# A change to a kernel

A Trainium2 kernel in Tile. Each change is traced through the code before it is run; then its result is given, and at the end why.

## The inputs

From the reference program:

~~~python
D_MODEL = 1024
BATCH = 1
SEQ = 256
DEPTH = 2
GRID_W = 64
CTX_LEN = 256
EPS = 1e-6
ROPE_BASE = 10000.0
A_HEADS = 8
A_KV_HEADS = 2
A_HEAD_DIM = 64
A_WINDOW = 128
A_BLOCK = 128
A_Q = A_HEADS * A_HEAD_DIM
A_KV = A_KV_HEADS * A_HEAD_DIM
A_OUT = A_Q
B_HEADS = 8
B_Q_RANK = 256
B_KV_RANK = 128
B_NOPE_DIM = 64
B_ROPE_DIM = 32
B_V_DIM = 64
B_QBLOCK = 128
B_OUT = B_HEADS * B_V_DIM
C_HEADS = 4
C_KEY_DIM = 64
C_VAL_DIM = 128
C_GATE_RANK = 16
C_GATE_TAU = 16.0
C_CHUNK = 64
C_QK = C_HEADS * C_KEY_DIM
C_V = C_HEADS * C_VAL_DIM
C_OUT = C_V
FFN_DIM = 2816
CONV_W = 3
IN_DIM = A_Q + 2 * A_KV + B_Q_RANK + B_KV_RANK + B_ROPE_DIM + 2 * C_QK + 2 * C_V + 2 * C_GATE_RANK + 3 * D_MODEL
kernel_name = 'hybrid_dit_gqa_mla_gla_convffn'
_drawn_inputs = setup_inputs
def setup_inputs(seed: int = 0) -> dict:
    key = jax.random.key(seed)
    ks = jax.random.split(key, 28)
    L, D = DEPTH, D_MODEL
    def nrm(k, shape, scale):
        return jax.random.normal(k, shape, jnp.float32) * scale
    def gain(k, shape):
        return 1.0 + 0.1 * jax.random.normal(k, shape, jnp.float32)
    return {
        'x': nrm(ks[0], (BATCH, SEQ, D), 1.0),
        'c': nrm(ks[1], (BATCH, D), 1.0),
        'ctx': nrm(ks[2], (BATCH, CTX_LEN, D), 1.0),
        'c_ctx': nrm(ks[3], (D,), 1.0),
        'w_mod': nrm(ks[4], (L, D, 6 * D), 0.5 * D ** -0.5),
        'b_mod': nrm(ks[5], (L, 6 * D), 0.02),
        'norm_mix': gain(ks[6], (L, D)),
        'norm_ffn': gain(ks[7], (L, D)),
        'w_in': nrm(ks[8], (L, D, IN_DIM), D ** -0.5),
        'a_sink': nrm(ks[9], (L, A_HEADS), 0.5),
        'b_q_norm': gain(ks[10], (L, B_Q_RANK)),
        'b_kv_norm': gain(ks[11], (L, B_KV_RANK)),
        'b_w_uq': nrm(ks[12], (L, B_Q_RANK, B_HEADS * (B_NOPE_DIM + B_ROPE_DIM)), B_Q_RANK ** -0.5),
        'b_w_ukv': nrm(ks[13], (L, B_KV_RANK, B_HEADS * (B_NOPE_DIM + B_V_DIM)), B_KV_RANK ** -0.5),
        'c_w_gate': nrm(ks[14], (L, 2, C_GATE_RANK, C_QK), C_GATE_RANK ** -0.5),
        'c_b_gate': nrm(ks[15], (L, 2, C_QK), 0.02),
        'c_head_norm': gain(ks[16], (L, C_V)),
        'w_br_a': nrm(ks[17], (L, A_OUT, D), A_OUT ** -0.5),
        'w_br_b': nrm(ks[18], (L, B_OUT, D), B_OUT ** -0.5),
        'w_br_c': nrm(ks[19], (L, C_OUT, D), C_OUT ** -0.5),
        'w_out': nrm(ks[20], (L, D, D), D ** -0.5),
        'w_up': nrm(ks[21], (L, D, 2 * FFN_DIM), D ** -0.5),
        'conv_w': nrm(ks[22], (L, CONV_W, 2 * FFN_DIM), CONV_W ** -0.5),
        'conv_b': nrm(ks[23], (L, 2 * FFN_DIM), 0.02),
        'w_down': nrm(ks[24], (L, FFN_DIM, D), FFN_DIM ** -0.5),
        'final_norm': gain(ks[25], (D,)),
    }
def setup_inputs(seed=0):
    import zlib
    import numpy as np
    out = dict(_drawn_inputs(seed))
    spreads = {}
    factors = {'a_sink': 8.0,
     'b_q_norm': 8.0,
     'b_kv_norm': 8.0,
     'c_b_gate': 8.0,
     'c_head_norm': 3.606,
     'conv_b': 6.784}
    for name, (base, spread) in spreads.items():
        noise = np.random.default_rng([zlib.crc32(name.encode()), seed]).standard_normal(out[name].shape)
        drawn = base * np.exp(spread * noise) if base else spread * noise
        out[name] = __import__('jax').numpy.asarray(drawn.astype(out[name].dtype))
    for name, factor in factors.items():
        out[name] = (out[name] * factor).astype(out[name].dtype)
    return out
~~~

## The kernel

This version passes the check below. Parts that the changes do not touch are left out, as marked.

~~~python
import numpy as np
from contextlib import ExitStack
import concourse.bass as bass
from concourse import mybir
F32 = mybir.dt.float32
F32R = mybir.dt.float32r
I32 = mybir.dt.int32
U32 = mybir.dt.uint32
AF = mybir.ActivationFunctionType
ALU = mybir.AluOpType
AX = mybir.AxisListType
PSUM = bass.MemoryType.PSUM
L = 2
D = 1024
KT = 8
T = 256
NTOK = 512
EPS = 1e-6
FT = 22
GROUPS = [(0, 8), (8, 16), (16, 22)]
PPL = 267
O_BMOD, O_NMIX, O_NFFN, O_BQN, O_BKVN, O_CHN, O_CONVW, O_CONVB, O_CBG, O_SINK, O_FIN = 0, 48, 56, 64, 66, 67, 71, 203, 247, 251, 259
LEVELS = [64, 32, 16, 8, 4, 2, 1]
T_CR, T_BQ, T_BKV, T_AK, T_AQ, T_AV, T_G = 0, 3, 5, 6, 7, 11, 12
C_ID, C_TB, C_PERM, C_SEL, C_END = 0, 128, 384, 512, 514
C_COSA, C_SINA = 0, 256
L_MA, L_LV, L_BM, L_END = 0, 256, 256 + 5 * 32, 257 + 5 * 32
def hybrid(nc, tc, I, out, dbg=None, stop=None):
# ... lines 29 to 31 left out
    V, S, G = nc.vector, nc.scalar, nc.gpsimd
    def dump(name, tile_ap):
        if name in dbg:
            nc.sync.dma_start(dbg[name], tile_ap)
    def pool(name, bufs=1):
        return tc.tile_pool(name=name, bufs=bufs, reuse_waits="tile")
    base = es.enter_context(pool("base"))
    small = es.enter_context(pool("small", 2))
    ps = es.enter_context(tc.tile_pool(name="ps", bufs=3, space=PSUM))
    def psum(tag, w=512):
        return ps.tile([128, 512], F32, tag=tag, name="ps_" + tag, bufs=2)[:, :w]
    alt = [0]
    def pair2(tag=None):
        alt[0] ^= tag is None
        return ps.tile([128, 2, 512], F32, tag=tag or "ts"[alt[0]], name="ps_pair", bufs=1)
    def one(w=512):
        return pair2()[:, 0, :w]
    def wtile(name):
        return small.tile([128, 512], F32, tag="w", name=name, bufs=4)
    cst = base.tile([128, C_END], F32, name="cst")
# ... lines 52 to 54 left out
    pp = base.tile([128, L * PPL], F32, name="pp")
    ones = base.tile([128, 128], F32, name="ones")
    MOD = [base.tile([128, 2, 48], F32, name=f"mod{l}") for l in range(L)]
    AB = [base.tile([128, 2, 2, 2, 8], F32, name=f"ab{l}") for l in range(L)]
    MODH = base.tile([128, 2, 2, 48], F32, name="modh")
    idr = base.tile([128, 128], F32R, name="idr")
    mar = base.tile([128, 2, 128], F32R, name="mar")
    nsink = base.tile([128, L, 8], F32, name="nsink")
    sil = base.tile([128, 2, D], F32, name="sil")
    def load_x():
        r = []
        for k in range(KT):
            t = base.tile([128, NTOK], F32, tag=f"x{k}", name="x")
            nc.sync.dma_start(t, I["xT"][k])
            r.append(t)
        return r
    x = []
    V.memset(ones, 1.0)
    def P(l, o, n=1):
        return pp[:, l * PPL + o:l * PPL + o + n]
    wmb = [8]
    def modcol(mp, l, t, both, tags=("wm", "jk")):
        wm = mp.tile([128, D], F32, tag=tags[0], name="wm", bufs={"wm": wmb[0], "q": 2}.get(tags[0], 1))
        nc.sync.dma_start(wm, I["wmod"][l, t])
        for s in range(2 if both else 1):
            jk = mp.tile([128, D], F32, tag=tags[1], name="jk", bufs=1)
            V.scalar_tensor_tensor(out=jk, in0=wm, scalar=1.0, in1=sil[:, s], op0=ALU.mult, op1=ALU.mult,
                                   accum_out=MOD[l][:, s, t:t + 1])
    def modhalf(mp, l, t):
        def step(i, s, hold):
            c = slice(512 * i, 512 * i + 512)
            if s == 0:
                hold["wm"] = mp.tile([128, 512], F32, tag="wm", name="wm", bufs=2)
                nc.sync.dma_start(hold["wm"], I["wmod"][l, t][:, c])
            wm = hold["wm"]
            jk = mp.tile([128, 512], F32, tag="jk", name="jk", bufs=1) if s == 0 else wm
            V.scalar_tensor_tensor(out=jk, in0=wm, scalar=1.0, in1=sil[:, s, c], op0=ALU.mult, op1=ALU.mult,
                                   accum_out=MODH[:, i, s, t:t + 1])
# ... lines 93 to 96 left out
        return r
    def modsum(l, wh, n=2, halves=False):
        c = slice(8 * wh, 8 * wh + 8)
        b = P(l, O_BMOD + 8 * wh, 8).unsqueeze(1).to_broadcast([128, n, 8])
        dst = MOD[l][:, 0:n, c]
        if halves:
            V.tensor_tensor(out=dst, in0=MODH[:, 0, :, c], in1=MODH[:, 1, :, c], op=ALU.add)
        V.tensor_tensor(out=dst, in0=dst, in1=b, op=ALU.add)
    def ab(l, sub, both=True):
        w = P(l, O_NMIX if sub == 0 else O_NFFN, 8)
        for s in range(2 if both else 1):
            V.scalar_tensor_tensor(out=AB[l][:, sub, s, 0], in0=MOD[l][:, s, 8 * (3 * sub + 1):8 * (3 * sub + 1) + 8],
                                   scalar=1.0, in1=w, op0=ALU.add, op1=ALU.mult)
            V.tensor_copy(AB[l][:, sub, s, 1], MOD[l][:, s, 24 * sub:24 * sub + 8])
    def mcol(l, which, s, j):
        return MOD[l][:, s, 8 * which + j:8 * which + j + 1]
    wn = [0]
    lo_mix = [1, 1, 0]
    def lo_on_pool(a, b, c=0):
        lo_mix[:] = [a, b, c]
    rings = [(es.enter_context(pool("ring")), 4)]
    def open_ring(st, name, n):
        rings.append((st.enter_context(pool(name)), n))
        st.callback(rings.pop)
    def load_w(ap, ncols):
        ring, n = next(r for i, r in enumerate(rings) if wn[0] % sum(c for _, c in rings) < sum(c for _, c in rings[:i + 1]))
        raw = ring.tile([128, 512], F32, tag="raw", name="raw", bufs=n)
        nc.sync.dma_start(raw[:, :ncols], ap)
        hi = ring.tile([128, 512], F32R, tag="whi", name="whi", bufs=n)
        lo = ring.tile([128, 512], F32R, tag="wlo", name="wlo", bufs=n)
        S.copy(hi[:, :ncols], raw[:, :ncols])
        wn[0] += 1
        e = G if lo_mix[2] % lo_mix[1] < lo_mix[0] else V
        lo_mix[2] += 1
        e.tensor_tensor(out=lo[:, :ncols], in0=raw[:, :ncols], in1=hi[:, :ncols].bitcast(F32), op=ALU.subtract)
        return hi, lo
    def mm3(o, ah, al, bh, bl, start, stop):
        mm(o, ah, bh, start=start, stop=False)
        mm(o, ah, bl, start=False, stop=False)
        mm(o, al, bh, start=False, stop=stop)
    def unit(ap, ah, al, w, nk=8, c0=0, p=None, pre=None):
        p = psum("mm", w) if p is None else p
        for k0 in range(0, nk, 4):
            n = min(4, nk - k0)
            hi, lo = pre.pop(0) if pre else load_w(ap[:, 128 * k0:128 * (k0 + n)], 128 * n)
            for kk in range(n):
                k = k0 + kk
                c = slice(kk * 128, kk * 128 + 128)
                mm3(p, hi[:, c], lo[:, c], ah[k][:, c0:c0 + w], al[k][:, c0:c0 + w], k == 0, k == nk - 1)
        return p
    def split(src, hi, lo, eng=None):
        S.copy(hi, src)
        (eng or V).tensor_tensor(out=lo, in0=src, in1=hi.bitcast(F32), op=ALU.subtract)
    def rsqrt(ss, n, inv_n):
        v = small.tile([128, 16], F32, tag="rv", name="rv")[:, :n]
        y = small.tile([128, 16], F32, tag="ry", name="ry")[:, :n]
        t = small.tile([128, 16], F32, tag="rt", name="rt")[:, :n]
# ... lines 154 to 179 left out
        parts = [acc, sq] if len(tiles) == KT else [acc]
        hold = {}
        def sums(hook=None):
            p = psum("o")
            hold["b"] = psum("o", w) if w > T else p[:, T:T + w]
            for a in parts:
                for i in range(nt):
                    mm(p[:, i:i + 1], a[:, i * 128:i * 128 + 128], ones[:, 0:1], start=a is acc and i == 0, stop=a is parts[-1] and i == nt - 1)
            if hook:
                hook()
            r, rk = rsqrt(p[:, :nt], nt, 1.0 / nfeat)
            hold["dg"] = dg = wtile("dg")
            for i in range(nt):
                V.tensor_scalar(out=dg[:, 128 * i:128 * i + 128], in0=ident, scalar1=r[:, i:i + 1], scalar2=rk * scale, op0=ALU.mult, op1=ALU.mult)
        def spread():
            mm(hold["b"], ones, hold["dg"][:, :w], start=True, stop=True)
            return hold["b"]
        return sums, spread
    def rms_bcast(tiles, w, nfeat, c0=0, hook=None):
        sums, spread = rms_steps(tiles, w, nfeat, c0)
        sums(hook)
        return spread()
    Hh = [None] * KT
    Hl = [None] * KT
    def hmod(l, sub, k, streams, rb, new=True):
        if streams[0] == 0 and new:
            Hh[k] = base.tile([128, 512], F32R, tag=f"hh{k}", name="hh")
            Hl[k] = base.tile([128, 512], F32R, tag=f"hl{k}", name="hl")
        tt = wtile("ht")
        for i, s in enumerate(streams):
# ... lines 210 to 215 left out
            V.scalar_tensor_tensor(out=Hl[k][:, c], in0=tt[:, r], scalar=b, in1=Hh[k][:, c].bitcast(F32),
                                   op0=ALU.add, op1=ALU.subtract)
    def norm(l, sub, s, new=True, keep=None):
        sums, spread = rms_steps(x, T, D, T * s)
        hold = []
        def second():
            rb = spread()
            if keep is not None:
                S.copy(keep, rb)
                rb = keep
            hold.append(rb)
        return [sums, second] + [lambda k=k: hmod(l, sub, k, [s], hold[0], new) for k in range(KT)]
    def run(steps, i, plan):
        for _ in range(plan.get(i, 0)):
            if steps:
                steps.pop(0)()
    UNITS = {0: 1, 2: 1, 3: 2, 4: 2, 5: 2, 6: 2}
    UP4 = {1: 1, 4: 1, 5: 3, 6: 3, 7: 2}
    FIRST = {0: 1, 2: 1, 3: 2, 4: 2, 5: 2, 6: 2}
    carried = []
    cbs = []
    def sil_load(mp, s):
        cb = mp.tile([128, D], F32, name=f"cb{s}")
        nc.sync.dma_start(cb, I["cb"][:, s])
        S.activation(sil[:, s], cb, AF.Tanh, scale=0.5)
        S.activation(cb, cb, AF.Copy, scale=0.5)
        cbs.append(cb)
    def constants():
        for s in range(2):
            V.scalar_tensor_tensor(out=sil[:, s], in0=sil[:, s], scalar=1.0, in1=cbs[s], op0=ALU.add, op1=ALU.mult)
        S.copy(idr, ident)
        mst = wtile("mst")
        nc.scalar.dma_start(mst[:, :256], I["lvl"][:, L_MA:L_MA + 256])
        S.copy(mar, mst[:, :256].rearrange("p (a b) -> p a b", a=2))
        for l in range(L):
            S.activation(nsink[:, l], P(l, O_SINK, 8), AF.Copy, scale=-1.0)
    def layer(l):
        last = l == L - 1
        lo_on_pool(0, 1)
        W = T if last else NTOK
        NS = W // T
        win = I["win"]
        st = ExitStack()
        def inunit(t, w, p=None, pre=None):
            return unit(win[l, t], Hh, Hl, w, p=p, pre=pre)
        def inload(t):
            return [load_w(win[l, t][:, 512 * i:512 * i + 512], 512) for i in range(2)]
# ... lines 263 to 266 left out
        NU = len(p7)
        with pool(f"mods{l}") as mp:
            if not last:
                cs = mp.tile([128, 2 * KT], F32, name="cs")
# ... lines 271 to 274 left out
                s32 = mp.tile([128, KT, 32], F32, name="s32")
                th = mp.tile([128, 2 * KT], F32, name="thm")
# ... lines 277 to 281 left out
                def mods_sum(k):
                    wm = mp.tile([128, KT, 256], F32, tag="wm0", name="wm0", bufs=4)
# ... lines 284 to 294 left out
                def mods_turn(k):
                    pc = pm[:, 256 * (k % 2):256 * (k % 2) + 4]
                    row = rows.pop(k)
                    for i in range(2):
                        mm(pc[:, 2 * i:2 * i + 2], row[:, 128 * i:128 * i + 128], sel, start=True, stop=True)
                    o = AB[0][:, 0, :, :, k]
                    S.activation(o[:, :, 0], pc[:, 2:4], AF.Identity, scale=P(0, O_NMIX + k), bias=c1[:, k:k + 1])
                    S.activation(o[:, :, 1], pc[:, 0:2], AF.Identity, bias=P(0, O_BMOD + k))
                rows = {}
                rb = rms_bcast(x, NTOK, D, hook=lambda: mods_sum(0))
                c1 = mp.tile([128, KT], F32, name="c1")
# ... lines 306 to 331 left out
        def slot(i, w, dt=F32, name="xs"):
            if last:
                return slots.tile([128, w], dt, tag=f"s{i}", name=name)
            return base.tile([128, NTOK], dt, tag=f"x{i}", name=name)
# ... lines 336 to 338 left out
        cqh = [yb_.tile([128, W], F32R, name=f"cqh{i}") for i in range(2)]
        cql = [yb_.tile([128, W], F32R, name=f"cql{i}") for i in range(2)]
        ckh = yb_.tile([128, NTOK], F32R, name="ckh")
        ckl = yb_.tile([128, NTOK], F32R, name="ckl")
        cgk = yb_.tile([96, NTOK], F32, name="cgk")
        av_ = yb_.tile([128, 4, 2, 2, 64], F32R, name="av")
        def k_tile(n):
            return yb_.tile([128, 2, NTOK], F32R, tag="kh", name="kh")[:n]
        def l_tile(n):
            return yb_.tile([128, 2, NTOK], F32R, tag="kl", name="kl")[:n]
        def q_tile(n):
            return yb_.tile([128, 2, W], F32R, tag="q", name="q", bufs=2)[:n]
        def ytiles(n):
            return ([yb_.tile([128, W], F32R, tag=f"yh{j}", name=n + "h") for j in range(4)],
                    [yb_.tile([128, W], F32R, tag=f"yl{j}", name=n + "l") for j in range(4)])
        with pool(f"c{l}") as cp:
            qk = [cp.tile([128, 2, NTOK], F32, name=f"qk{t}") for t in range(2)]
            lvm = cp.tile([128, L_END - L_LV], F32, name="lvm")
            smask = wtile("smask")
            wgr = wtile("wgr")
            wg = cp.tile([128, 512], F32R, name="wg")
            cg = cp.tile([128, NTOK], F32R, name="cg")
# ... lines 361 to 372 left out
            t1 = small.tile([128, 256], F32, tag="r1", name="t1", bufs=1)
# ... lines 374 to 380 left out
            scr = [cp.tile([128, W], F32, name=f"scr{j}") for j in range(4)]
            def silu(j, p):
                th = cp.tile([128, W], F32, tag="ths", name="ths", bufs=1)
                S.activation(th, p, AF.Tanh, scale=0.5)
                V.scalar_tensor_tensor(out=scr[j], in0=th, scalar=1.0, in1=p, op0=ALU.add, op1=ALU.mult)
            cv = [slot(tt, 512, name="cv") for tt in range(4)]
            vbanks = []
            def load_c(h, half):
                return [load_w(I["wcv"][l, h, i], 512) for i in (2 * half, 2 * half + 1)]
            def values_c(h, half, tag, ws):
                if half == 0:
                    vbanks[:] = [psum(tag), psum(tag)]
                for b, o in enumerate(vbanks):
                    for k in range(4 * half, 4 * half + 4):
                        wh, wl = (w[:, 256 * (k % 2):256 * (k % 2) + 256] for w in ws[k // 2 % 2])
                        for i in range(2):
                            c = slice(256 * b + 128 * i, 256 * b + 128 * i + 128)
                            mm3(o[:, 256 * i:256 * i + 256], Hh[k][:, c], Hl[k][:, c], wh, wl, k == 0 and i == 0, k == KT - 1 and i == 1)
                    if half:
                        for i in range(2):
                            (V.tensor_copy if h == 0 or i else S.copy)(cv[2 * b + i][:, 256 * h:256 * h + 256], o[:, 256 * i:256 * i + 256])
            def lowrank(t0, n, w, wcol, hi, lo, scale=1.0):
                raw = []
                def project(i, pre):
                    rw = cp.tile([128, NTOK], F32, tag=f"lr{i}", name="lr")[:, :w]
# ... lines 406 to 410 left out
                    def end():
                        rb = spread()
                        for i in range(n):
                            V.scalar_tensor_tensor(out=raw[i], in0=raw[i], scalar=P(l, wcol + i), in1=rb, op0=ALU.mult, op1=ALU.mult)
                            split(raw[i], hi[i], lo[i])
                    late.append(lambda: (sums(), late.append(end)))
                return [(lambda i=i: inload(t0 + i), lambda pre, i=i: project(i, pre)) for i in range(n)]
            def values_a(pre):
                rw = cp.tile([128, NTOK], F32, tag="lr1", name="avr")
                S.copy(rw, inunit(T_AV, NTOK, pre=pre))
                def turn():
                    vt = psum("o")
                    for tt in range(4):
                        nc.tensor.transpose(vt[:, 128 * tt:128 * tt + 128], rw[:, 128 * tt:128 * tt + 128], ident)
                    split(vt.rearrange("p (a h d) -> p a h d", a=4, h=2), av_[:, :, :, 0], av_[:, :, :, 1])
                late.append(turn)
            late = []
            def settle():
                now, late[:] = late[:], []
                for f in now:
                    f()
            ahead = []
            def other():
                now, late[:] = late[:], []
                load, go = others.pop(0)
                go(ahead.pop() if ahead else load())
                if others:
                    ahead.append(others[0][0]())
                for f in now:
                    f()
# ... lines 441 to 448 left out
            lab = [cp.tile([128, 2 * NTOK], F32, tag="ex", name="lab", bufs=3).rearrange("p (a b) -> p a b", a=2) for t in range(2)]
            mn = [cp.tile([128, 2, NTOK], F32, tag=f"atd{t}", name="mn") for t in range(2)]
            bbt = [cp.tile([128, 2 * NTOK], F32, name=f"bb{t}") for t in range(2)]
# ... lines 452 to 471 left out
            atd = [cp.tile([128, 2, nd, 128], F32, tag=f"atd{t}", name="atd") for t in range(2)]
            ato = [cp.tile([128, 2, nd, 128], F32, name=f"ato{t}") for t in range(2)]
            atc = [cp.tile([128, 2, nd, 32], F32, name=f"atc{t}") for t in range(2)]
            def pairs(aa, t, q, k, n, f):
                for b in range(nd):
                    for hh in range(2):
                        r = slice(64 * hh, 64 * hh + 64)
                        for g in range(0, 128, n):
                            c = 128 * b + g
                            mm(aa[g:g + n, hh, n * b:n * b + n], k[r, c:c + n], q[r, n * f(c // n):n * f(c // n) + n], start=True, stop=True)
            def own(t):
                aa = pair2()
                pairs(aa, t, qk[t][:, 0], qk[t][:, 1], 32, lambda i: i)
                S.activation(atc[t], aa[:, :, :32 * nd].rearrange("p h (a b) -> p h a b", b=32), AF.Copy, scale=2.0)
            def factors(li, s, t):
                ex = cp.tile([128, 2 * NTOK], F32, tag="ex", name="ex", bufs=3).rearrange("p (a b) -> p a b", a=2)[:, :, :W]
                nb = W // (2 * s)
                def at(ap, o, d, n, w=1):
                    return bass.AP(ap.tensor, ap.offset + o, [list(ap.ap[0]), [d, 2], [2 * s, nb], [w, n]])
                mid = at(bbt[t], s - 1, NTOK + 1, 2 * s if s > 1 else s, 0)
                q_out, k_out = at(ex[:, 0], s, -s, s), at(ex[:, 1], 0, s, s)
                if s == 128:
                    md = cp.tile([128, 2, 2, nb], F32, tag="md", name="md", bufs=2)
# ... lines 495 to 502 left out
                elif s > 1:
                    df = cp.tile([128, 2 * W], F32, tag="df", name="df", bufs=2)
# ... lines 505 to 553 left out
            def rope_raw(t, w, scale):
                raw = wtile("araw")
                S.activation(raw[:, :w], inunit(t, w), AF.Copy, scale=scale)
                return raw
            sst = cp.tile([128, 2, 2, 128], F32, name="sst")
            qs, kxs = [], []
            for t in range(2):
                kx = cp.tile([128, 2 * NTOK], F32, tag="ex", name="kx", bufs=3).rearrange("p (a b) -> p a b", a=2)[:, :, :T]
# ... lines 562 to 571 left out
            ssq = cp.tile([128, 16], F32, name="ssq")
            def out_local(i, hh):
                o = psum("o", 256).rearrange("p (a b) -> p a b", a=2)
                for t in range(2):
                    vh = slice(128 * (2 * t + hh), 128 * (2 * t + hh) + 128)
                    mm(o[:, t], atd[t][:, hh, i], cv[i][:, vh], start=t == 0, stop=False)
                    mm(o[:, t], ato[t][:, hh, i ^ 1], cv[i ^ 1][:, vh], start=False, stop=i >= 2 and t == 1)
                return o
            def out_state(i, hh, o):
                r = slice(64 * hh, 64 * hh + 64)
                for t in range(2):
                    for d in range(2):
                        mm(o[:, t], qs[t][r, d, 128 * i:128 * i + 128], sst[r, t, d], start=False, stop=t == 1 and d == 1)
            def out_end(i, hh, o):
                if i not in osb:
                    osb[i] = slot(4 + i, 512, name="osb").rearrange("p (a b) -> p a b", a=4)
                S.copy(osb[i][:, hh::2], o)
                for t in range(2):
                    sq = small.tile([128, 256], F32, tag="r1", name="osq", bufs=1)[:, :128]
                    V.scalar_tensor_tensor(out=sq, in0=o[:, t], scalar=1.0, in1=osb[i][:, 2 * t + hh], op0=ALU.mult, op1=ALU.mult,
                                           accum_out=ssq[:, 4 * i + 2 * t + hh:4 * i + 2 * t + hh + 1])
# ... lines 593 to 601 left out
            def local(n):
                i = 2 if not last else 0
                early.append(out_local(i, n))
                if not last:
                    out_end(i, n, early[n])
# ... lines 607 to 618 left out
            for t in range(2):
                q_ = cp.tile([128, 2 * NTOK], F32, tag="ex", name="qs", bufs=3).rearrange("p (a b) -> p a b", a=2)[:, :, :T]
# ... lines 621 to 641 left out
            R = [slice(0, 64), slice(64, 128)]
            def q_halves(raw, q2):
                for i in range(2):
                    a = raw[R[i], :W]
                    S.copy(q2[R[i], i], a)
                    V.tensor_tensor(out=q2[R[1 - i], i], in0=a, in1=q2[R[i], i].bitcast(F32), op=ALU.subtract)
            def rope(raw, bank="mm"):
                rp = psum(bank, T)
                mm(rp, perm, raw[:, :T], start=True, stop=True)
                t1 = small.tile([128, 256], F32, tag="r1", name="t1", bufs=1)
                V.tensor_tensor(out=t1, in0=rp, in1=sinA, op=ALU.mult)
                G.tensor_tensor(out=raw[:, :T], in0=raw[:, :T], in1=cosA, op=ALU.mult)
                V.tensor_tensor(out=raw[:, :T], in0=raw[:, :T], in1=t1, op=ALU.add)
            k2, kl, q2 = k_tile(128), l_tile(128)[:, 0], q_tile(128)
            rope(roped[0], "o")
            for i in range(2):
                for r in R:
                    S.copy(k2[r, i], roped[0][R[i]])
                V.tensor_tensor(out=kl[R[i]], in0=roped[0][R[i]], in1=k2[R[i], i].bitcast(F32), op=ALU.subtract)
            ych, ycl = ytiles("yc")
            for h in range(4):
                yt = one(W)
                for i in range(2 * NS):
                    nc.tensor.transpose(yt[:, 128 * i:128 * i + 128], osb[i][:, h], ident)
                yy = scr[h]
                V.scalar_tensor_tensor(out=yy, in0=yt, scalar=P(l, O_CHN + h), in1=yy, op0=ALU.mult, op1=ALU.mult)
                split(yy, ych[h], ycl[h], G if h % 4 < (1, 1)[l] else V)
                if h == 1:
                    rope(roped[1], "o")
                    q_halves(roped[1], q2)
        dump(f"yc{l}", ych[0].bitcast(F32))
        lo_on_pool(*((1, 1), (1, 2))[l])
        gp = st.enter_context(pool(f"g{l}"))
        m = [gp.tile([128, W], F32, name=f"m{j}") for j in range(KT)]
        steps_m = [f for t in range(16, 32) for f in modhalf(gp, l, t)] if not last else []
        ya_ = {}
        def yah(j):
            if j not in ya_:
                ya_[j] = slot(j, W, F32R, name="yah")[:, :W]
            return ya_[j]
        yal = [slot(4 + j, W, F32R, name="yal")[:, :W] for j in range(4)]
        def merge(br, yh, yl, j, first):
            gt = []
            def gate():
                gps = inunit(T_G + 8 * br + j, W)
                gt.append(m[j] if first else gp.tile([128, W], F32, tag="gt", name="gt", bufs=2))
                S.activation(gt[0], gps, AF.Tanh, scale=0.5)
            def product():
                p = unit(I["wbr"][l, br, j], yh, yl, W, nk=4)
                r = V.scalar_tensor_tensor(out=gt[0], in0=gt[0], scalar=1.0, in1=p, op0=ALU.add, op1=ALU.mult)
                if not first:
                    r = V.tensor_tensor(out=m[j], in0=m[j], in1=gt[0], op=ALU.add)
                return r.ins
            return [gate, product]
        def lead(steps, n):
            k = len(steps)
            return [f for i in range(-n, k) for f in ([steps[i + n][0]] if i + n < k else []) + ([steps[i][1]] if i >= 0 else [])]
        st2 = ExitStack()
        common = st2.enter_context(pool(f"att{l}"))
        def attn_run(first, prep, fills, masked, sinks):
            hd = {}
            tl = {}
            def scores(j, sidx, qt):
                qk_ = hd[j][0]
                w = 512 if sidx == 0 else 256
                kc = slice(0 if sidx == 0 else T, NTOK)
                qc = slice(T * sidx + 128 * qt, T * sidx + 128 * qt + 128)
                sp = pair2("s")
                mk = masked and sidx == 0
                n = len(qk_[0])
                for a, i in [(a, i) for a in range(n) for i in range(2)] if masked else [(a, i) for i in range(2) for a in range(n)]:
                    q, k = qk_[i][a]
                    mm(sp[:, i, :w], q[:, qc], k[:, kc], start=a == 0, stop=a == n - 1 and not mk)
                if mk:
                    for i in range(2):
                        mc = slice(128 * (1 - qt), 128 * (1 - qt) + 128)
                        mm(sp[:, i, mc], idr, mar[:, qt], start=False, stop=True)
                st_ = small.tile([128, 8], F32, tag="st", name="st_", bufs=4)
                ng = V.tensor_reduce(st_[:, 2:4], sp[:, :, :w], axis=AX.X, op=ALU.max, negate=True)
                if sinks:
                    ng = V.tensor_tensor(out=st_[:, 2:4], in0=st_[:, 2:4], in1=nsink[:, l, j::4], op=ALU.min)
                    V.tensor_tensor(out=st_[:, 0:2], in0=st_[:, 2:4], in1=nsink[:, l, j::4], op=ALU.subtract)
                if steps_m:
                    with tc.issue_after(ng.ins):
                        for _ in range(2):
                            steps_m.pop(0)()
                pts = [common.tile([128, 512], F32, tag="p", name="p", bufs=(4, 6)[l])[:, :w] for _ in range(2)]
                for i in range(2):
                    S.activation(pts[i], sp[:, i, :w], AF.Exp, bias=st_[:, 2 + i:3 + i], accum_out=st_[:, 4 + i:5 + i])
                if sinks:
                    S.activation(st_[:, 0:2], st_[:, 0:2], AF.Exp)
                    V.tensor_tensor(out=st_[:, 4:6], in0=st_[:, 4:6], in1=st_[:, 0:2], op=ALU.add)
                V.reciprocal(st_[:, 6:8], st_[:, 4:6])
                for i in range(2):
                    (G if i < (0, 1)[l] else V).tensor_scalar(out=pts[1 - i], in0=pts[1 - i], scalar1=st_[:, 7 - i:8 - i], scalar2=None, op0=ALU.mult)
                tl[j, sidx, qt] = pts
            def values(j, sidx, qt):
                nk = 4 if sidx == 0 else 2
                pts = tl.pop((j, sidx, qt))
                if qt == 0:
                    for g in "hl":
                        tl[g] = [common.tile([128, 4, T], F32R, tag="pt" + g, name="pt" + g, bufs=2)[:, :nk] for _ in range(2)]
                    if sidx == 0:
                        tl["o"] = [psum("o") for _ in range(2)]
                pth, ptl = tl["h"], tl["l"]
                tp = pair2("t")
                for i in range(2):
                    for b in range(nk):
                        c = slice(128 * b, 128 * b + 128)
                        nc.tensor.transpose(tp[:, i, c], pts[i][:, c], ident)
                for i in range(2):
                    tv = tp[:, i, :128 * nk].rearrange("p (a b) -> p a b", b=128)
                    dh, dl = pth[i][:, :, 128 * qt:128 * qt + 128], ptl[i][:, :, 128 * qt:128 * qt + 128]
                    S.copy(dh, tv)
                    V.tensor_tensor(out=dl, in0=tv, in1=dh.bitcast(F32), op=ALU.subtract)
                return None if qt == 0 else lambda: outputs(j, sidx)
            def outputs(j, sidx):
                _, v, y_ = hd[j]
                nk = 4 if sidx == 0 else 2
                pth, ptl, op = tl["h"], tl["l"], tl["o"]
                cc = slice(T * sidx, T * sidx + T)
                for i in range(2):
                    for b in range(nk):
                        vb = 4 - nk + b
                        full = lambda: mm(op[i][:, cc], v[:, vb, i].rearrange("p a d -> p (a d)"), pth[i][:, b], start=b == 0, stop=b == nk - 1)
                        if b == 0:
                            full()
                        mm(op[i][0:64, cc], v[:, vb, i, 0], ptl[i][:, b], start=False, stop=False)
                        if b > 0:
                            full()
                if sidx == NS - 1:
                    y = common.tile([128, W], F32, tag="y", name="y", bufs=1)
                    for i in range(2):
                        r = slice(64 * i, 64 * i + 64)
                        S.copy(y[r], op[i][64:128, :W])
                        V.tensor_tensor(out=y[r], in0=op[i][0:64, :W], in1=y[r], op=ALU.add)
                    split(y, *y_(), G if (0, 0)[l] else V)
            steps = [(j, s, q) for j in range(4) for s in range(NS) for q in range(2)]
            hd[0] = first
            parts = []
            def step_on():
                if parts:
                    parts.pop(0)()
            per = 2 // NS
            nfill = [per] * (len(steps) + 1)
            nfill[len(steps) // 2] -= 1
            if per == 2:
                nfill[0] -= 1
            fills = list(fills)
            for i, stp in enumerate(steps + [None]):
                if stp is not None:
                    scores(*stp)
                    if stp[1:] == (0, 0):
                        parts, ready = prep(stp[0] + 1)
                    step_on()
                    if stp[1:] == (NS - 1, 1):
                        while parts:
                            step_on()
                        if ready:
                            hd[stp[0] + 1] = ready()
                pv = values(*steps[i - 1]) if i else None
                for n in range(nfill[i]):
                    fills.pop(0)()
                    if n == 0 and pv:
                        pv()
                        pv = None
                    if last:
                        step_on()
                if pv:
                    pv()
            return hd.get(4)
        kb, yb = [], []
        def prep_b(pr):
            if pr == 4:
                return [], None
            vb = common.tile([128, 4, 2, 2, 64], F32R, tag="vb", name="vb", bufs=2)
            kf, qfs, kv = [], [], []
            def keys():
                kv.extend(load_w(I["wukv"][l, pr], 256))
                kp = psum("mm")
                mm3(kp, kv[0][:, :128], kv[1][:, :128], ckh, ckl, True, True)
                for i in range(2):
                    kf.append(wtile("kf")[0:64])
                    S.copy(kf[i], kp[64 * i:64 * i + 64])
            def queries(hh):
                uqh, uql = load_w(I["wuq"][l, pr][:, 256 * hh:256 * hh + 256], 256)
                qp = psum("mm", W)
                for k in range(2):
                    c = slice(128 * k, 128 * k + 128)
                    mm3(qp, uqh[:, c], uql[:, c], cqh[k], cql[k], k == 0, k == 1)
                qf = wtile("qf")[:96, :W]
                S.copy(qf[0:64], qp[0:64])
                t1 = small.tile([128, 256], F32, tag="r1", name="t1", bufs=1)
                V.tensor_tensor(out=t1[64:96], in0=qp[64:96, :T], in1=tabB[64:96], op=ALU.mult)
                V.tensor_tensor(out=qf[64:96, :T], in0=qp[96:128, :T], in1=tabB[96:128], op=ALU.mult)
                V.tensor_tensor(out=qf[64:96, :T], in0=qf[64:96, :T], in1=t1[64:96], op=ALU.add)
                if NS == 2:
                    S.copy(qf[64:96, T:], qp[64:96, T:])
                qfs.append(qf)
            def vals():
                p = psum("mm")
                for tt in range(4):
                    c = slice(128 * tt, 128 * tt + 128)
                    mm3(p[:, c], ckh[:, c], ckl[:, c], kv[0][:, 128:256], kv[1][:, 128:256], True, True)
                split(p.rearrange("p (a h d) -> p a h d", a=4, h=2), vb[:, :, :, 0], vb[:, :, :, 1])
            def ready():
                if pr == 0:
                    kb.extend([k_tile(96), l_tile(96)])
                    for i in range(2):
                        split(cgk[64:96], kb[0][64:96, i], kb[1][64:96, i])
                qq = []
                for i in range(2):
                    split(kf[i], kb[0][0:64, i], kb[1][0:64, i])
                    qb = q_tile(96)
                    qh, ql = qb[:, 0], qb[:, 1]
                    split(qfs[i], qh, ql)
                    qq.append([(qh, kb[0][:, i]), (qh, kb[1][:, i]), (ql, kb[0][:, i])])
                return qq, vb, lambda: (yb[0][pr], yb[1][pr])
            return [keys, vals, lambda: queries(0), lambda: queries(1)], ready
        def prep_a(j):
            if j == 4:
                return prep_b(0)
            q, qt = [], [] if j else [q2]
            parts = [] if j == 0 else [lambda: q.append(rope_raw(T_AQ + j, W, 0.125)), lambda: rope(q[0])]
            def ready():
                if j:
                    qt.append(q_tile(128))
                    q_halves(q[0], qt[0])
                return [[(qt[0][:, i], k2[:, i]), (qt[0][R[i], i], kl[R[i]])] for i in range(2)], av_, lambda: (yah(j), yal[j])
            return parts, ready
        fills = lead([merge(2, ych, ycl, j, True) for j in range(KT)], (0, 2)[l])
        first = attn_run(prep_a(0)[1](), prep_a, fills, True, True)
        dump(f"ya{l}", yah(0).bitcast(F32))
        yb.extend(ytiles("yb"))
        attn_run(first, prep_b, lead([merge(0, [yah(i) for i in range(4)], yal, j, False) for j in range(KT)], (0, 0)[l]), False, False)
        dump(f"yb{l}", yb[0][0].bitcast(F32))
        st2.close()
        lo_on_pool(*((0, 1), (1, 2))[l])
        mo = st.enter_context(pool(f"mo{l}"))
        mh, ml = [], []
        for j in range(KT):
            r = [f() for f in merge(1, *yb, j, False)][1]
            mh.append(mo.tile([128, W], F32R, name=f"mh{j}"))
            ml.append(mo.tile([128, W], F32R, name=f"ml{j}"))
            S.activation(mh[j], m[j], AF.Copy, scale=0.5)
            r = V.scalar_tensor_tensor(out=ml[j], in0=m[j], scalar=0.5, in1=mh[j].bitcast(F32), op0=ALU.mult, op1=ALU.subtract).ins
            if not last:
                with tc.issue_after(r):
                    modcol(yb_, 0, 32 + j, True, ("q", "kl"))
        if not last:
            modsum(l, 2, halves=True)
            modsum(l, 3, halves=True)
            modsum(l, 4)
            ab(l, 1)
        dump(f"m{l}", m[0])
        if not last:
            x[:] = load_x()
        lo_on_pool(0, 1)
        hsteps = []
        if last:
            for k in range(KT):
                Hh[k] = base.tile([128, NTOK], F32R, tag=f"hh{k}", name="xeh")
                Hl[k] = base.tile([128, NTOK], F32R, tag=f"hl{k}", name="xel")
                split(AB[l][:, 1, 0, 1, k:k + 1].to_broadcast([128, 2]), Hh[k][:, T - 2:T], Hl[k][:, T - 2:T])
        for s in range(NS):
            c = slice(T * s, T * s + T)
            for j in range(KT):
                p = unit(I["wout"][l, j], mh, ml, T, c0=T * s)
                V.scalar_tensor_tensor(out=x[j][:, c], in0=p, scalar=mcol(l, 2, s, j), in1=x[j][:, c], op0=ALU.mult, op1=ALU.add)
                run(hsteps, j, UNITS)
                if last:
                    a = AB[l][:, 1, 0, 0, j:j + 1]
                    S.activation(Hh[j][:, T:NTOK], x[j][:, :T], AF.Copy, scale=a)
                    V.scalar_tensor_tensor(out=Hl[j][:, T:NTOK], in0=x[j][:, :T], scalar=a, in1=Hh[j][:, T:NTOK].bitcast(F32),
                                           op0=ALU.mult, op1=ALU.subtract)
            while hsteps:
                hsteps.pop(0)()
            rb = x[0][:, T:]
            hsteps = norm(l, 1, s, False, rb) if last else norm(l, 1, s)
        st.close()
        dump(f"xm{l}", x[0])
        with pool(f"f{l}") as fp, ExitStack() as rst:
            nf = (3, 2)[l]
            ps_s, ps_t = pair2("s"), pair2("t")
            p4 = [ps_s[:, 0], ps_s[:, 1], ps_t[:, 0], ps_t[:, 1]]
            for s in range(NS):
                q = slice(T * s, T * s + T)
                for k in range(KT):
# ... lines 930 to 943 left out
            def bank(w):
                turn[0] += 1
                t = ("mmst", "mmoo")[l][turn[0] % 4]
                return psum("mm", w) if t == "m" else psum("o", w) if t == "o" else pair2(t)[:, 0, :w]
            def up(i):
                if i >= 4:
                    return unit(I["wup"][l, i], Hh, Hl, W, p=bank(W))
                if not last:
                    return p4[i]
                u = fp.tile([128, T], F32, tag="ue", name="ue", bufs=2)
                cu = small.tile([128, 1], F32, tag="cu", name="cu")
                V.tensor_copy(cu, p4[i][:, 0:1])
                V.tensor_tensor(out=u, in0=p4[i][:, 2:T + 2], in1=rb, op=ALU.mult)
                S.activation(u, u, AF.Identity, bias=cu)
                return u
            def conv(p, t):
                y = fp.tile([128, NTOK], F32, tag="cy", name="cy", bufs=4)[:, :W]
                w = [P(l, O_CONVW + 44 * i + t) for i in range(3)]
                S.activation(y, p, AF.Identity, bias=P(l, O_CONVB + t), scale=w[1])
                pv = p.rearrange("p (s t) -> p s t", t=T)
                yv = y.rearrange("p (s t) -> p s t", t=T)
                V.scalar_tensor_tensor(out=yv[:, :, 1:], in0=pv[:, :, :T - 1], scalar=w[0], in1=yv[:, :, 1:], op0=ALU.mult, op1=ALU.add)
                V.scalar_tensor_tensor(out=yv[:, :, :T - 1], in0=pv[:, :, 1:], scalar=w[2], in1=yv[:, :, :T - 1], op0=ALU.mult, op1=ALU.add)
                return y
            mtodo = {}
            if not last:
                def later(key, l, tiles, both=True):
                    mtodo.setdefault(key, []).extend([lambda t=t: modcol(fp, l, t, both) for t in tiles])
                for i in range(4):
# ... lines 973 to 983 left out
            def todo(key, ins):
                with tc.issue_after(ins):
                    for g in mtodo.pop(key, []):
                        g()
            def inner(f):
                g = conv(up(2 * f), f)
                v = conv(up(2 * f + 1), FT + f)
                th = fp.tile([128, NTOK], F32, tag="th", name="th", bufs=2)[:, :W]
# ... lines 992 to 994 left out
                hi = fp.tile([128, W], F32R, tag="ach", name="ach", bufs=nac)
                lo = fp.tile([128, W], F32R, tag="acl", name="acl", bufs=nac)
# ... lines 997 to 1027 left out
    xo = es.enter_context(pool("xo")).tile([128, KT, T], F32, name="xo")
# ... lines 1029 to 1050 left out
    def ang(rot):
        n = rot // 4
        inv = np.power(np.float32(10000.0), -np.arange(n, dtype=np.float32) / np.float32(n)).astype(np.float32)
        return np.concatenate([row[:, None] * inv, col[:, None] * inv], 1).astype(np.float32)
# ... lines 1055 to 1072 left out
def _tiles(w, cols):
    K = w.shape[0]
    n = len(cols) // 128
    return w[:, cols].reshape(K // 128, 128, n, 128).transpose(2, 1, 0, 3).reshape(n, 128, K)
# ... lines 1077 to 1087 left out
    win, win7, wcv, wbr, wout, wup, wup4, wdn, wuq, wukv, wmod = ([] for _ in range(11))
    o = np.cumsum([0, 512, 128, 128, 256, 128, 32, 256, 256, 512, 512, 32, 3072])
    aq, ak, av, bq, bkv, bkr, cq, ck, cv, cr, cg, gt = [np.arange(o[n], o[n + 1]) for n in range(12)]
    for l in range(L):
        b = l * PPL
        def put(off, a):
            pp[:, b + off:b + off + a.shape[0]] = a.T
# ... lines 1095 to 1109 left out
        first = np.concatenate([misc, ck, cq, cr[:256]])
# ... lines 1111 to 1139 left out
def kernel(**inputs):
# ... lines 1141 to 1145 left out
    aps = {k: nc.dram_tensor(k, a.shape, mybir.dt.from_np(a.dtype), kind="ExternalInput").ap() for k, a in arrays.items()}
    out = nc.dram_tensor("out", (KT, 128, T), F32, kind="ExternalOutput").ap()
# ... lines 1148 to 1153 left out
~~~

## The check

Each version is built for the chip and then run in the instruction-level simulator with its race detector on. The run must end, and the outputs must be finite and agree with the reference within bounds. A version can fail by a data race, a semaphore race, a deadlock, NaN or inf, wrong values, a read of memory that it has not written, or a refusal by the build. The simulator fills memory that was never written with NaN and refuses most reads of bytes that still belong to an earlier tile. Tile gives a tile its slot at its first write; tiles of one tag take their slots in the order in which the code first writes them, while other ready work may be reordered; a deadlock over slots is found when the kernel is built. The race detector takes semaphore waits and drains, with what follows from them, as order. Queue order serves between TensorE's matmuls and transposes, except in the row-tile case below; on another engine it does not order a compute instruction's write after an earlier compute instruction's read, whatever the distance. It also counts as data races, when nothing orders them, two engines on one PSUM bank and 32-partition quadrant, reads included; two matmuls from different row tiles of one tiling mode into one bank and quadrant; and two Pool instructions in which different Q7 cores both read or both write the same 16 partitions, the cores being counted from each operand's start partition. A wait on an engine's compute instruction covers its earlier compute instructions. Most reads of SBUF or PSUM bytes last written under another tensor's name are refused, padding included.

## Change 1, to the kernel above

~~~diff
--- before.py
+++ after.py
@@ -684,10 +684,10 @@
             gt = []
             def gate():
                 gps = inunit(T_G + 8 * br + j, W)
-                gt.append(m[j] if first else gp.tile([128, W], F32, tag="gt", name="gt", bufs=2))
+                gt.append(m[j] if first else gp.tile([128, W], F32, tag="gt", name="gt", bufs=3))
                 S.activation(gt[0], gps, AF.Tanh, scale=0.5)
             def product():
-                p = unit(I["wbr"][l, br, j], yh, yl, W, nk=4)
+                p = unit(I["wbr"][l, br, j], *((yh, yl) if yl else yh), W, nk=4)
                 r = V.scalar_tensor_tensor(out=gt[0], in0=gt[0], scalar=1.0, in1=p, op0=ALU.add, op1=ALU.mult)
                 if not first:
                     r = V.tensor_tensor(out=m[j], in0=m[j], in1=gt[0], op=ALU.add)
@@ -698,11 +698,12 @@
             return [f for i in range(-n, k) for f in ([steps[i + n][0]] if i + n < k else []) + ([steps[i][1]] if i >= 0 else [])]
         st2 = ExitStack()
         common = st2.enter_context(pool(f"att{l}"))
-        def attn_run(first, prep, fills, masked, sinks):
+        def attn_runs(first, prep, fills, nfill):
             hd = {}
             tl = {}
             def scores(j, sidx, qt):
                 qk_ = hd[j][0]
+                masked = sinks = j < 4
                 w = 512 if sidx == 0 else 256
                 kc = slice(0 if sidx == 0 else T, NTOK)
                 qc = slice(T * sidx + 128 * qt, T * sidx + 128 * qt + 128)
@@ -721,7 +722,7 @@
                 if sinks:
                     ng = V.tensor_tensor(out=st_[:, 2:4], in0=st_[:, 2:4], in1=nsink[:, l, j::4], op=ALU.min)
                     V.tensor_tensor(out=st_[:, 0:2], in0=st_[:, 2:4], in1=nsink[:, l, j::4], op=ALU.subtract)
-                if steps_m:
+                if steps_m and (j, sidx, qt) != (0, 0, 0):
                     with tc.issue_after(ng.ins):
                         for _ in range(2):
                             steps_m.pop(0)()
@@ -776,23 +777,18 @@
                         S.copy(y[r], op[i][64:128, :W])
                         V.tensor_tensor(out=y[r], in0=op[i][0:64, :W], in1=y[r], op=ALU.add)
                     split(y, *y_(), G if (0, 0)[l] else V)
-            steps = [(j, s, q) for j in range(4) for s in range(NS) for q in range(2)]
+            steps = [(j, s, q) for j in range(8) for s in range(NS) for q in range(2)]
             hd[0] = first
             parts = []
             def step_on():
                 if parts:
                     parts.pop(0)()
-            per = 2 // NS
-            nfill = [per] * (len(steps) + 1)
-            nfill[len(steps) // 2] -= 1
-            if per == 2:
-                nfill[0] -= 1
             fills = list(fills)
             for i, stp in enumerate(steps + [None]):
                 if stp is not None:
                     scores(*stp)
                     if stp[1:] == (0, 0):
-                        parts, ready = prep(stp[0] + 1)
+                        parts, ready = prep(stp[0] + 1) if stp[0] < 7 else ([], None)
                     step_on()
                     if stp[1:] == (NS - 1, 1):
                         while parts:
@@ -809,11 +805,9 @@
                         step_on()
                 if pv:
                     pv()
-            return hd.get(4)
+            assert not fills
         kb, yb = [], []
         def prep_b(pr):
-            if pr == 4:
-                return [], None
             vb = common.tile([128, 4, 2, 2, 64], F32R, tag="vb", name="vb", bufs=2)
             kf, qfs, kv = [], [], []
             def keys():
@@ -844,6 +838,10 @@
                     c = slice(128 * tt, 128 * tt + 128)
                     mm3(p[:, c], ckh[:, c], ckl[:, c], kv[0][:, 128:256], kv[1][:, 128:256], True, True)
                 split(p.rearrange("p (a h d) -> p a h d", a=4, h=2), vb[:, :, :, 0], vb[:, :, :, 1])
+            def out():
+                if not yb:
+                    yb.extend(ytiles("yb"))
+                return yb[0][pr], yb[1][pr]
             def ready():
                 if pr == 0:
                     kb.extend([k_tile(96), l_tile(96)])
@@ -856,11 +854,11 @@
                     qh, ql = qb[:, 0], qb[:, 1]
                     split(qfs[i], qh, ql)
                     qq.append([(qh, kb[0][:, i]), (qh, kb[1][:, i]), (ql, kb[0][:, i])])
-                return qq, vb, lambda: (yb[0][pr], yb[1][pr])
+                return qq, vb, out
             return [keys, vals, lambda: queries(0), lambda: queries(1)], ready
         def prep_a(j):
-            if j == 4:
-                return prep_b(0)
+            if j >= 4:
+                return prep_b(j - 4)
             q, qt = [], [] if j else [q2]
             parts = [] if j == 0 else [lambda: q.append(rope_raw(T_AQ + j, W, 0.125)), lambda: rope(q[0])]
             def ready():
@@ -870,17 +868,26 @@
                 return [[(qt[0][:, i], k2[:, i]), (qt[0][R[i], i], kl[R[i]])] for i in range(2)], av_, lambda: (yah(j), yal[j])
             return parts, ready
         fills = lead([merge(2, ych, ycl, j, True) for j in range(KT)], (0, 2)[l])
-        first = attn_run(prep_a(0)[1](), prep_a, fills, True, True)
-        dump(f"ya{l}", yah(0).bitcast(F32))
-        yb.extend(ytiles("yb"))
-        attn_run(first, prep_b, lead([merge(0, [yah(i) for i in range(4)], yal, j, False) for j in range(KT)], (0, 0)[l]), False, False)
+        fills += lead([merge(0, [yah(i) for i in range(4)], yal, j, False) for j in range(KT)], 0)
+        third = [merge(1, yb, None, j, False) for j in range(KT)]
+        ng = 3
+        fills += [g for g, _ in third[:ng]]
+        nslot = 8 * NS * 2 + 1
+        nfill = [2 // NS] * nslot
+        nfill[0] = 2
+        nfill[-1] += 1
+        attn_runs(prep_a(0)[1](), prep_a, fills, nfill)
+        while steps_m:
+            steps_m.pop(0)()
         dump(f"yb{l}", yb[0][0].bitcast(F32))
         st2.close()
         lo_on_pool(*((0, 1), (1, 2))[l])
         mo = st.enter_context(pool(f"mo{l}"))
         mh, ml = [], []
         for j in range(KT):
-            r = [f() for f in merge(1, *yb, j, False)][1]
+            r = third[j][1]()
+            if j + ng < KT:
+                third[j + ng][0]()
             mh.append(mo.tile([128, W], F32R, name=f"mh{j}"))
             ml.append(mo.tile([128, W], F32R, name=f"ml{j}"))
             S.activation(mh[j], m[j], AF.Copy, scale=0.5)
~~~

### Trace

1. Hunks in order.
 - `gt` goes from 2 to 3 bufs in pool `g{l}`. `product` unpacks `yh` when `yl` is falsy.
 - `attn_run` becomes `attn_runs`, with `masked = sinks = j < 4`.
 - `steps_m` is skipped at the first score step.
 - `steps` covers j in 0..7, and the inner `nfill` computation, with its `nfill[len(steps) // 2] -= 1`, is gone. `prep` is not called past j = 7, and `assert not fills` is added.
 - `prep_b` loses its pr == 4 exit and gains `out`, which makes the `yb` tiles (tags `yh0..3`, `yl0..3`) lazily. `prep_a` forwards j >= 4.
 - One fill list now holds branch 2, branch 0 and three gates of branch 1. The tail drains `steps_m` and runs the `third` products with gates three ahead.

2. Does the argument unpacking work? Branches 2 and 0 pass non-empty lists as `yl`, giving `unit(ap, yh, yl, W, nk=4)`. Branch 1 passes `yb`, empty at construction but the same list object, with `yl` None. When its products run, `*yb` gives two lists of four tiles. The arity is right.

3. Does the fill count satisfy the assert? `lead` returns 16 entries for eight pairs, with n = 0 or n = 2. The total is 16 + 16 + 3 = 35. For l = 0, NS = 2 and `nslot` = 33, so `nfill` is 2, then 31 ones, then 2, which is 35. For l = 1, NS = 1 and `nslot` = 17, so it is 2, fifteen 2s, then 3, again 35. The list ends empty in both layers.

4. Is `gt` deep enough? The branch 0 gates are each followed by their own product, so one is live. After them come three branch 1 gates, for three live. In the tail, `third[j][1]()` consumes one before `third[j + ng][0]()` writes the next. Three buffers cover that, and no slot cycle appears.

5. Does `steps_m` still drain? `modhalf` is partly left out. Its `step(i, s, hold)` suggests four steps per t, so 64 in all. Thirty-one score steps pop two each, and the `while` takes whatever remains before `modsum(l, 2, halves=True)`. The count does not matter to that drain.

6. Is the mask and sink choice right per j? j 0..3 keeps `masked` and `sinks` true, and `nsink[:, l, j::4]` sees only j < 4. j 4..7 has both false and unpacks three pairs from `prep_b`. At (7, NS-1, 1), `ready` is None and is guarded. The `hd` indices run 0..7, each set before its scores.

7. Can `yb` overwrite `ych` while it is still read? `out` first runs inside `outputs(4, NS - 1)`, called by pv at i = 20 for l = 0. Branch 2 is fills 0..15, popped by i = 14. Its reads precede the first `yb` write in code order, and a tile takes its slot at first write. `k_tile(96)` is first written in `ready` after `scores(3, 1, 1)`, as the last reader of `k2` is traced. Both of these reuses are in order.

8. The remaining ordering is branch 0 against its inputs `yah`/`yal`. Calling `yah(i)` early only makes the tile object, and gives no slot yet. Each is written by `split(y, *y_(), ...)` in `outputs(j, NS - 1)`. The list carries no guard that the products come later, so the loop has to be walked for l = 0.
 - i = 0: `nfill[0]` = 2, fills 0 and 1. No pv.
 - i = 1: fill 2. In general, trip i pops fill i + 1.
 - i = 8: fill 9, with the old subtraction at the middle gone.
 - i = 15: fill 16, the branch 0 gate for j = 0. It reads only `Hh`, `Hl` and weights.
 - i = 16: fill 17, the branch 0 product for j = 0.

9. What does pv hold at i = 16? `steps[15]` is (3, 1, 1), four entries per j. `values(3, 1, 1)` returns `lambda: outputs(3, 1)`. The loop body is `fills.pop(0)()` and only then `if n == 0 and pv: pv()`. So the product is traced before `outputs(3, 1)`, whose `sidx == NS - 1` branch is the only writer of `yah(3)` and `yal[3]`.

10. Does that product touch index 3? `unit(..., nk=4)` loops k = 0..3 and issues `mm3(p, ..., ah[k][:, c0:c0 + w], al[k][:, c0:c0 + w], ...)`. At k = 3 it reads all 512 columns of `yah(3)` and `yal[3]`. Nothing has written either under that name. Their slots are base tags `x3` and `x7`, which last held `cv[3]` and `osb[3]`. A read traced ahead of its only write cannot be given a dependency on it; the later write can only be held behind the read. Reordering of ready work does not reverse that.

11. Did the earlier version avoid this? Its first run ended with pv at its own i = 16, and the branch 0 fills began only in the second call, so all four y tiles were written. For l = 1 of the new code, trip i pops fills 2i and 2i + 1. At i = 8, fill 16 (gate) runs, then pv = `outputs(3, 0)`, then fill 17 (product). That layer is in order, so the off-by-one belongs to layer 0 alone.

12. Do later accesses carry other faults? The branch 1 products run after the loop, when the last trip's pv has written `yb[0][3]` and `yb[1][3]`: at the final trip n = 0 is a gate, then pv. The `gt` growth is 2 KiB per partition in layer 0, and the pool total cannot be formed because declarations are left out. The new operands are the same kinds on the same engines. The PSUM tags `mm`, `o`, `s`, `t` keep their users, and Tile orders their banks.

13. Weighing: the premature product in layer 0 is certain on every schedule, since trace order fixes it. It would be met as a TensorE read of `yah(3)`/`yal[3]` bytes never written under those names. A build-time objection to an unwritten tile is the lesser alternative, and a space refusal is less likely still. The forecast is a refused read of unwritten or foreign bytes.

Verdict before the run: it reads memory that it has not written, or goes out of bounds (chance of passing: 4 in 100).

### Result

The version read memory that it had not written, or went out of bounds.

~~~text
RuntimeError: Attempt to read data for sbuf tensor yah_2297 (id: 358) accessed memory that's potentially conflicting with
  - rot_2208 (line 335, 
~~~

## Trying a fix

Steps 8 to 10 found it: `yah_2297` (id 358) is read at trip 16 of layer 0 on bytes still under `rot_2208`, the slot's tile from line 335; the message is cut there. A repair must keep fill 17 behind that trip's `pv`; the fault is `nfill[0] = 2`.

~~~diff
--- before.py
+++ after.py
@@ -875,6 +875,5 @@
         nslot = 8 * NS * 2 + 1
         nfill = [2 // NS] * nslot
-        nfill[0] = 2
-        nfill[-1] += 1
+        nfill[-1] = 3
         attn_runs(prep_a(0)[1](), prep_a, fills, nfill)
         while steps_m:
~~~

Layer 0 pops 32 ones and 3, layer 1 sixteen 2s and 3: both 35, so `assert not fills` holds. In layer 0 trip 16 pops the gate, then `outputs(3, 1)` writes, and trip 17 pops the product. Three branch 1 gates in the last trip still fit three `gt` buffers. The build already accepted the space; a later fault hidden by the stopped run is the remaining risk, and a small one. Chance of passing: 88 in 100.

The patched version passed the check.

The pass confirms that moving the first branch 0 product to trip 17 of layer 0 cures the fault (the patched version was not run on a chip). It gives up one early fill: in layer 0 the fills of trips 0 to 31 after the first come a trip later, so all three branch 1 gates fall in the last trip. Layer 1 keeps its counts. The message gives no index, but of the four `yah` tiles only `yah(3)` is unwritten when the product is traced at trip 16 of the unpatched version: `outputs(0, 1)`, `outputs(1, 1)` and `outputs(2, 1)` are traced in trips 4, 8 and 12.

## Why change 1 failed

The deciding rule comes from the code: a fill popped first in a trip is traced ahead of that trip's `pv()`, so a product must not be first in the trip whose `pv` writes its last input, nor come in an earlier trip. The check adds its refusal of a read of bytes last written under another tensor's name. Before the change, the first call of `attn_run` returned before the branch 0 fills began. A chip would be harmed: by the code's order the product is formed from the slot's old bytes and added into `m[0]`.

The trace in hindsight. The forecast was right. Steps 8 to 10 decided it. Recounted: both layers pop 35 fills, layer 1 writes `yah(3)` between fills 16 and 17, and the `gt` depth holds. Step 10's "last held `cv[3]`" leaned on left-out lines and is not borne out, as the message names `rot`, whose `slot` call is not printed; line 335 is the `base.tile` return of `slot`, which only layer 0 takes. Step 5's 64 steps rested on the partly hidden `modhalf`. The result settles step 13's doubt between a build objection and a refused read. The patched version's pass bears out steps 2, 4, 6 and 7 in the simulator.

To carry over. When two runs of interleaved fills are merged into one list, index the first consumer's trip against the trip that writes its last input, in each layer, and check whether the fill is popped before or after the deferred writer within that trip.
